# A change to a kernel

A Trainium2 kernel in raw Bass. Each change is traced through the code before it is run; then its result is given, and at the end why.

## The inputs

From the reference program:

~~~python
D_MODEL = 1024
BATCH = 1
SEQ = 256
DEPTH = 2
PLE_DIM = 256
SC_WIDTH = 512
SC_CONV = 3
GLA_HEADS = 4
GLA_DK = 64
GLA_DV = 128
GLA_GATE_RANK = 16
GLA_TAU = 16.0
GLA_CHUNK = 64
MLA_HEADS = 4
MLA_NOPE = 128
MLA_ROPE = 64
MLA_V = 128
MLA_Q_RANK = 256
MLA_KV_RANK = 128
ROPE_THETA = 10000.0
Q_BLOCK = 128
N_GROUPS = 8
EXPERTS_PER_GROUP = 8
N_EXPERTS = N_GROUPS * EXPERTS_PER_GROUP
TOP_K = 2
EXPERT_HIDDEN = 256
MOE_BLOCK = 128
DN_ALPHA = (2 * DEPTH) ** 0.25
DN_BETA = (8 * DEPTH) ** -0.25
LN_EPS = 1e-5
RMS_EPS = 1e-6
GLA_QK = GLA_HEADS * GLA_DK
GLA_VW = GLA_HEADS * GLA_DV
MLA_QK = MLA_NOPE + MLA_ROPE
MLA_VW = MLA_HEADS * MLA_V
IN_SPLIT_SIZES = (SC_WIDTH, SC_WIDTH, SC_WIDTH,
                  GLA_QK, GLA_QK, GLA_VW, GLA_GATE_RANK, GLA_VW,
                  MLA_Q_RANK, MLA_KV_RANK, MLA_ROPE,
                  D_MODEL, D_MODEL, D_MODEL)
BR_WIDTH = SC_WIDTH + GLA_VW + MLA_VW
kernel_name = "hybrid_conv_gla_mla_hmoe_deepnorm"
~~~

The reference program's inputs, by name, type and shape:

~~~text
x: float32 [1, 256, 1024]
p: float32 [2, 1, 256, 256]
positions: int32 [1, 256]
ln0_g: float32 [1024]
ln0_b: float32 [1024]
w_in: float32 [2, 1024, 6608]
w_conv: float32 [2, 3, 512]
w_gla_gate: float32 [2, 16, 256]
b_gla_gate: float32 [2, 256]
gla_norm_g: float32 [2, 128]
mla_q_norm_g: float32 [2, 256]
mla_kv_norm_g: float32 [2, 128]
w_uq: float32 [2, 256, 768]
w_ukv: float32 [2, 128, 1024]
w_br: float32 [2, 1536, 1024]
w_o: float32 [2, 1024, 1024]
ln1_g: float32 [2, 1024]
ln1_b: float32 [2, 1024]
w_grp: float32 [2, 1024, 8]
b_grp: float32 [2, 8]
w_exp: float32 [2, 1024, 8, 8]
b_exp: float32 [2, 8, 8]
w_gate: float32 [2, 64, 1024, 256]
w_up: float32 [2, 64, 1024, 256]
w_down: float32 [2, 64, 256, 1024]
ln2_g: float32 [2, 1024]
ln2_b: float32 [2, 1024]
w_ple_gate: float32 [2, 1024, 1024]
b_ple_gate: float32 [2, 1024]
w_ple_up: float32 [2, 256, 1024]
ln3_g: float32 [2, 1024]
ln3_b: float32 [2, 1024]
~~~

## The kernel

This version passes the check below. Parts that the changes do not touch are left out, as marked.

~~~python
from contextlib import ExitStack
import numpy as np
import concourse.bass as bass
from concourse import mybir
F32 = mybir.dt.float32
I32 = mybir.dt.int32
U32 = mybir.dt.uint32
ALU = mybir.AluOpType
ACT = mybir.ActivationFunctionType
AX = mybir.AxisListType
D, SEQ, DEPTH, PLE = 1024, 256, 2, 256
T, K = SEQ // 128, D // 128
SC, GH, DK, DV, LR, CH = 512, 4, 64, 128, 16, 64
TAU = 16.0
MH, NOPE, ROPE, MV, QR, KVR = 4, 128, 64, 128, 256, 128
NG, EPG, NE, HID = 8, 8, 64, 256
ALPHA = float((2 * DEPTH) ** 0.25)
LN_EPS, RMS_EPS = 1e-5, 1e-6
SCALE = float((NOPE + ROPE) ** -0.5)
NLG = NG + NE
C_B, C_C, C_X = 0, SC, 2 * SC
C_QK = 3 * SC
C_V = C_QK + 2 * GH * DK
C_LR = C_V + GH * DV
C_R = C_LR + LR
C_LAT = C_R + GH * DV
LAT = QR + KVR + ROPE
C_GATE = C_LAT + LAT
RING = 12
SLOT = 2048
GROUPS = NE // 4
OVER = 16
ALLG = GROUPS + OVER // 4
ROUND = 2
JOBS = ["xT0_lo", "xT0_hi", "xT1_lo", "xT1_hi", "lat", "grP", "gqk", "vecT", "glr", "z", "latT", "krT", "gvQ",
# ... lines 36 to 42 stand in the diff
    JOBS += [f"gate_{_b}P", f"gate_{_b}Q", f"br_{_b}0", f"br_{_b}1"]
    if _b == "a":
        JOBS += ["ybT"]
JOBS += ["mT0_lo", "mT0_hi", "mT1_lo", "mT1_hi", "wo00", "wo01", "wo10", "wo11", "x1T0_lo", "x1T0_hi", "none", "none", "logit0", "x1T1_lo", "x1T1_hi", "none",
         "none", "rank", "none", "none", "none", "none", "acc0", "acc1"]
JOBS += ["pu0", "pTr", "x2T0_hi", "pu1", "pg00", "x2T0_lo", "x2T1_hi", "pg10", "none", "x2T1_lo", "pg11", "none",
         "none", "pg01", "none", "none"]
assert len(JOBS) % 4 == 0
JOBS_OF = [len([j for j in JOBS[p::4] if j != "none"]) for p in range(4)]
UNITS = ["lat0", "lat1", "gr0", "gr1", "gqk0", "gqk1", "gv0", "gv1", "uq", "ukv", "ab0", "ab1", "ac0", "ac1",
         "ax0", "ax1"]
for _b in BRANCHES:
    UNITS += [f"gate_{_b}00", f"gate_{_b}10", f"gate_{_b}11", f"gate_{_b}01", f"wbr_{_b}0", f"wbr_{_b}1"]
UNITS += ["wo_00", "wo_01", "wo_10", "wo_11", "ln1"]
MOE0 = len(UNITS)
MOE_UNITS = ALLG * 12
TAIL = ["p", "pup", "pgw00", "pgw01", "pgw10", "pgw11", "bple", "ln2", "ln3"]
TAIL0 = MOE0 + MOE_UNITS
PER_LAYER = TAIL0 + len(TAIL)
OVERG = OVER // 4
MID = GROUPS // 2
SIG, MERGED, EARLY, LATE, XSLOT = RING + 1, RING, RING + 2, RING + 8, RING + 9
SLOTS = RING + 10
def plan():
    order, last, landings, over_landings, layers = list(range(RING)), {}, {}, {}, []
    last[order[-1]], landings[order[-1]] = 0, 1
    for L in range(DEPTH):
        r = [order[(MOE0 + i) % RING] for i in range(RING)]
        gate = [[EARLY + 1, EARLY + 2, EARLY + 5, r[0]], [r[6], LATE, SIG, MERGED]]
        up = [r[1:5], r[7:11]]
        down = [[EARLY, EARLY + 3, EARLY + 4, r[5]], [r[11], XSLOT, EARLY + 4, r[5]]]
        slots = [order[q % RING] for q in range(MOE0)]
        for s in range(ALLG):
            slots += gate[s % 2] + up[s % 2] + down[s % 2]
        slots += [r[0], r[1], r[2], r[3], r[6], r[7], r[8], r[9], r[10]]
        prev, land, over = [], [], []
        for i in range(RING, SLOTS):
            last[i] = None
        for q, slot in enumerate(slots):
            prev.append(last.get(slot))
            last[slot] = 1 + L * PER_LAYER + q
            table = over_landings if MOE0 + 12 * MID <= q < MOE0 + 12 * (MID + OVERG) else landings
            table[slot] = table.get(slot, 0) + 1
            land.append(landings.get(slot, 0))
            over.append(over_landings.get(slot, 0))
        carried = order[-1]
        order = [r[4], r[5], r[11], r[0], r[1], r[2], r[3], r[6], r[7], r[8], r[9], r[10]]
        layers.append(dict(slots=slots, prev=prev, land=land, over=over, carried=carried))
    return layers
PLAN = plan()
SMALL_LOADS = 17
IDLE = {"first LayerNorm": 3, "first x": 1, "first xT": 1, "router": 0, "second LayerNorm": 6}
ROUND_LINKS, OVER_LINKS, TABLE_LINKS = 0, 0, 15
PAIRS = (MID - 2) // 2
def build(nc, a):
    ctx = ExitStack()
    with ctx:
        def sb(name, shape, dt=F32):
            return ctx.enter_context(nc.sbuf_tensor(name, shape, dt))
        def sem(name):
            return ctx.enter_context(nc.semaphore(name))
        ring = sb("ring", [128, RING, SLOT])
        x = sb("x", [128, T, D])
        xT = sb("xT", [128, K, SEQ])
        ident = sb("ident", [128, 128])
        gmask = sb("gmask", [128, 128], I32)
        smask = sb("smask", [128, 128])
        tri = sb("tri", [128, 128])
        ones = sb("ones", [128, 128])
        iota = sb("iota", [128, NE])
        iota32m = sb("iota32m", [128, 7])
        cos = sb("cos", [128, T, ROPE // 2])
        sin = sb("sin", [128, T, ROPE // 2])
        pads = sb("pads", [128, 2560])
        qpad = pads[:, 0:1024].rearrange("p (h n) -> p h n", h=GH)
        ATm = pads[:, 1024:2048].rearrange("p (t h n) -> p t h n", t=T, h=GH)
        krp = pads[:, 2048:2560].rearrange("p (t i n) -> p t i n", t=T, i=2)
        mats = sb("mats", [128, 1288])
        wlr = mats[:, 0:128].rearrange("p (k n) -> p k n", k=K)
        gnorm = mats[:, 128:256]
# ... lines 123 to 132 left out
        rstd = sb("rstd", [128, T])
        NS = 19592
        S = sb("scratch", [128, NS])
# ... lines 136 to 151 left out
        merged = v2(oM, T, D)
# ... lines 153 to 250 left out
        ring_free = sem("ring_free")
# ... lines 252 to 256 left out
        ln0_full, lnT_ready, xfinal = sem("ln0_full"), sem("lnT_ready"), sem("x_final")
# ... lines 258 to 332 left out
        def once(eng, name, L):
            if name in DVE_STEPS:
                eng.wait_ge(dve_steps, len(DVE_STEPS) * L + DVE_STEPS.index(name) + 1)
            else:
                eng.wait_ge(ev[name], L + 1)
        def alone(eng):
            eng.sem_inc(passed, 1)
# ... lines 340 to 346 left out
        def xT_turn(L, rnd, t):
            return 6 * L + 2 * rnd + t + 1
        def power(L, what, t=0):
            return {"ln0": 1 + t, "lat": 3 + 8 * L, "o": 4 + 8 * L, "ln1": 5 + 8 * L + t, "ln2": 7 + 8 * L + t,
# ... lines 351 to 353 left out
        def _(sp):
# ... lines 355 to 357 left out
            def wait_slot(q, L):
                slot, prev = PLAN[L]["slots"][q], PLAN[L]["prev"][q]
                if prev is not None:
                    sp.wait_ge(ring_free, prev + 1)
# ... lines 362 to 370 left out
                elif slot >= RING:
                    reader = unit_pos("wbr_b1" if slot == LATE else f"gate_{BRANCHES[-1]}01")
                    sp.wait_ge(ring_free, 1 + L * PER_LAYER + reader + 1)
# ... lines 374 to 400 left out
            for L in range(DEPTH):
                for q, name in enumerate(UNITS):
                    if q == 4:
                        if L == 0:
                            sp.dma_start(slot_ap(PLAN[0]["carried"]), a["ln0"].rearrange("g d -> (g d)").unsqueeze(0)
                                         .to_broadcast([128, 2 * D])).then_inc(landed[PLAN[0]["carried"]], 16)
# ... lines 407 to 415 left out
                    elif name.startswith("gate_"):
                        c0 = C_GATE + D * BROW[name[5]] + 512 * int(name[6])
# ... lines 418 to 422 left out
                    elif name == "ln1":
                        issue(q, L, a["ln1"][L:L + 1, :, :].rearrange("l g d -> l (g d)")
                              .to_broadcast([128, 2 * D]), slot_ap(PLAN[L]["slots"][q]))
                def load(q, n, experts, arrived, step=None, skipped=0):
                    slot, w = PLAN[L]["slots"][q + n], (a["w_gate"], a["w_up"], a["w_down"])[n // 4]
                    if skipped:
                        sp.wait_ge(ring_free, PLAN[L]["prev"][q + n] + 1 - skipped)
                    elif step is None:
                        wait_slot(q + n, L)
                    else:
                        sp.wait_ge(ring_free, step + (PLAN[L]["prev"][q + n] + 1))
# ... lines 434 to 471 left out
                with sp.Else():
                    load_part(MID, GATE_UP, None, 12 * OVERG)
                    load_part(MID - 1, DOWN_HI)
                    sp.sem_inc(ring_free, 12 * OVERG)
                    for q in range(MOE0 + 12 * MID, MOE0 + 12 * (MID + OVERG)):
                        sp.sem_inc(over_landed[PLAN[L]["slots"][q]], 16)
# ... lines 478 to 484 left out
                for i, name in enumerate(TAIL):
                    q = TAIL0 + i
                    if name in ("ln2", "ln3"):
                        issue(q, L, a[name][L:L + 1, :, :].rearrange("l g d -> l (g d)")
                              .to_broadcast([128, 2 * D]), slot_ap(PLAN[L]["slots"][q]))
                    elif name == "p":
                        rows_unit(q, L, a["p"], 0, T, 0, PLE)
                    elif name == "pup":
                        rows_unit(q, L, a["w_ple_up"], 0, 2, 0, D)
                    elif name.startswith("pgw"):
                        rows_unit(q, L, a["w_ple_gate"], 512 * int(name[4]), 4, 512 * int(name[3]), 512)
                    elif name == "bple":
                        issue(q, L, a["b_ple_gate"][L:L + 1, :].to_broadcast([128, D]),
                              slot_ap(PLAN[L]["slots"][q])[:, 0:D])
# ... lines 499 to 505 left out
        def _(pool):
            for sm in (*free, x_ready):
                pool.sem_inc(sm, 1)
# ... lines 509 to 531 left out
            def rsqrt_of_norm(L, what, t, n):
                pool.wait_ge(power_in, n)
                rsqrt(rstd[:, t:t + 1], mv[:, t, 1:2], LN_EPS, power(L, what, t))
# ... lines 535 to 561 left out
        def _(pe):
# ... lines 563 to 600 left out
            pending = [0]
            def pe_release(n):
                pending[0] += n
            def flush(ins):
                if pending[0]:
                    ins.then_inc(ring_free, pending[0])
                    pending[0] = 0
            def product(out, lhsT, rhs, more=False, signal=None):
# ... lines 609 to 613 left out
                if signal is not None:
                    ins.then_inc(signal, 1)
# ... lines 616 to 623 left out
            def transposes_of_x(prefix, rnd, L, t):
                for n, part in enumerate(("lo", "hi")):
                    name = f"{prefix}{t}_{part}"
                    start_job(name, L)
                    if n == 0:
                        pe.wait_ge(x_ready, xT_turn(L, rnd, t) + 1)
# ... lines 630 to 661 left out
            for L in range(DEPTH):
# ... lines 663 to 676 left out
                pe.wait_ge(xfinal, xT_turn(L, 0, 1))
# ... lines 678 to 827 left out
                once(pe, "t4_cx_ready", L)
# ... lines 829 to 860 left out
                once(pe, "u_ready", L)
# ... lines 862 to 923 left out
                        start_job(f"br_{b}{t}", L)
                    for k in range(4):
                        ins = mm(half(f"br_{b}{t}", h), yT[b][:, k, 128 * t:128 * t + 128], w[:, k, :],
                                 start=(k == 0), stop=(k == 3))
                        if k == 0:
                            flush(ins)
                    if h == 1:
                        end_job(f"br_{b}{t}", ins)
                def merged_transposes(t):
                    pe.wait_ge(merged_ready, 2 * L + t + 1)
                    for n, part in enumerate(("lo", "hi")):
                        name = f"mT{t}_{part}"
                        start_job(name, L)
                        for kk in range(4):
                            k = 4 * n + kk
                            ins = pe.transpose(half(name, 0)[:, kk * 128:kk * 128 + 128],
                                               merged[:, t, k * 128:k * 128 + 128], ident[:, :])
                            if kk == 0:
                                flush(ins)
                        end_job(name, ins)
                for n, b in enumerate(BRANCHES):
                    gate(n, b)
                    if b == "a":
                        once(pe, "ya_ready", L)
                    else:
                        wait_read(pe, {"b": "ybT", "c": "yc"}[b], L)
                    branch(b, 0, 0)
                    branch(b, 0, 1)
                    branch(b, 1, 0)
                    if n == len(BRANCHES) - 1:
                        merged_transposes(0)
                    branch(b, 1, 1)
                    pe_release(2)
                    if b == "a":
                        yb_transposes()
                wo = [f"wo_{n}{i}" for n in range(2) for i in range(2)]
                wait_xT("mT", L, 0)
                tm_quarter("wo00", wo, xT, L, 0, 0)
                merged_transposes(1)
                tm_quarter("wo01", wo, xT, L, 0, 1)
                wait_xT("mT", L, 1)
                def mixed_transposes(t, n):
                    name = f"x1T{t}_{('lo', 'hi')[n]}"
                    start_job(name, L)
                    pe.wait_ge(mixed, 4 * L + 2 * t + n + 1)
                    for kk in range(4):
                        k = 4 * n + kk
                        ins = pe.transpose(half(name, 0)[:, kk * 128:kk * 128 + 128],
                                           x[:, t, k * 128:k * 128 + 128], ident[:, :])
                        if kk == 0:
                            flush(ins)
                    end_job(name, ins)
                def logits(t, n):
                    wait_read(pe, f"x1T{t}_{('lo', 'hi')[n]}", L)
                    if (t, n) == (0, 0):
                        start_job("logit0", L)
                    out = half("logit0", 0) if t == 0 else half("rank", 1)
                    for k in range(4 * n, 4 * n + 4):
                        ins = mm(out[:, 0:NLG], x1T[t][:, k, :], wr[:, k, :], start=(k == 0), stop=(k == K - 1))
                        if k == 0:
                            flush(ins)
                    if (t, n) == (0, 1):
                        end_job("logit0", ins)
                    elif n == 1:
                        ins.then_inc(second_logits, 1)
                def rank_of_first_tile():
                    start_job("rank", L)
                    once(pe, "asg0_ready", L)
                    r = half("rank", 0)
                    mm(r[:, 0:NE], tri[:, :], asg[:, 0, :], start=True, stop=True, skip_group_check=True)
                    mm(r[:, NE:3 * NE], ones[:, :], asg[:, 0, :].unsqueeze(1).to_broadcast([128, 2, NE]),
                       start=False, stop=False, skip_group_check=True).then_inc(first_rank, 1)
                def first_tile_mixed():
                    mixed_transposes(0, 0)
                    mixed_transposes(0, 1)
                tm_quarter("wo10", wo, xT, L, 1, 0, {3: first_tile_mixed})
                pe_release(2)
                logits(0, 0)
                logits(0, 1)
                tm_quarter("wo11", wo, xT, L, 1, 1, {3: lambda: mixed_transposes(1, 0), 6: rank_of_first_tile})
# ... lines 1004 to 1014 stand in the diff
                mixed_transposes(1, 1)
                logits(1, 1)
                once(pe, "alpha_ready", L)
                begin_acc(0)
                def gather_of_first_tile():
                    wait_read(pe, "logit0", L)
                    pe.wait_ge(first_P, L + 1)
                    once(pe, "xp0_ready", L)
                    for k in range(K):
                        mm(ps[:, k // 4, (k % 4) * 128:(k % 4) * 128 + 128], xT[:, k, 0:128], Psel[0][:, 0, :],
                           start=(k % 4 == 0), stop=False, skip_group_check=True)
                def gather_of_second_tile(c):
                    pe.wait_ge(P_ready, c)
                    once(pe, "xp_ready", L)
                    for k in range(K):
                        if k == 4:
                            once(pe, "xp_high_ready", L)
                        ins = mm(ps[:, k // 4, (k % 4) * 128:(k % 4) * 128 + 128], xT[:, k, 128:256], Psel[0][:, 1, :],
                                 start=False, stop=True, skip_group_check=True)
                        if k == 3:
                            ins.then_inc(gathered_low, 1)
                    ins.then_inc(gathered, 1)
                gather_of_first_tile()
                keep_clock(ps[:, 7, :].rearrange("p (a n) -> p a n", a=4), IDLE["router"])
                once(pe, "asg_ready", L)
                r = half("rank", 0)
                mm(r[:, NE:2 * NE], tri[:, :], asg[:, 1, :], start=False, stop=True, skip_group_check=True)
                end_job("rank", mm(r[:, 2 * NE:3 * NE], ones[:, :], asg[:, 1, :], start=False, stop=True,
                                   skip_group_check=True))
                pe_release(1)
                begin_acc(1).then_inc(ev["acc_begun"], 1)
                def slot_of(s, n, arrived, count, step):
                    q = MOE0 + 12 * s + n
                    turn = 16 * PLAN[L][count][q]
                    slot = PLAN[L]["slots"][q]
                    pe.wait_ge(arrived[slot], turn if isinstance(step, int) else step * (16 if n < 10 else 32) + turn)
                    return slot_ap(slot)
                def gather(c, pb):
                    pe.wait_ge(P_ready, c)
                    for k in range(K):
                        for t in range(T):
                            ins = mm(ps[:, k // 4, (k % 4) * 128:(k % 4) * 128 + 128], xT[:, k, 128 * t:128 * t + 128],
                                     Psel[pb][:, t, :], start=(t == 0), stop=(t == T - 1))
                        if k == 3:
                            ins.then_inc(gathered_low, 1)
                    ins.then_inc(gathered, 1)
                def gather_taken(c):
                    pe.wait_ge(xg_a, c)
                    pe.wait_ge(xg_d, c)
                def gate_up(s, arrived, count, step=0, first=False, between=None, taken=None):
                    for i in range(2):
                        w = [slot_of(s, 4 * i + j, arrived, count, step).rearrange("p (k n) -> p k n", k=K)
                             for j in range(4)]
                        for k in range(K):
                            if taken is not None and i == 0 and k % 4 == 0:
                                pe.wait_ge(xg_a if k == 0 else xg_d, taken)
                            for j in range(4):
                                ins = mm(ps[32 * j:32 * j + 32, 2, i * 256:i * 256 + 256],
                                         xgT[:, k, 32 * j:32 * j + 32], w[j][:, k, :],
                                         start=(k == 0), stop=(k == K - 1))
                                if i == 0 and k == 0 and j == 0 and not first:
                                    ins.then_inc(ring_free, 1)
                                if i == 1 and k == K - 1 and j == 2:
                                    ins.then_inc(ring_free, 3)
                        if i == 0:
                            ins.then_inc(ring_free, 4)
                            if between is not None:
                                between()
                    ins.then_inc(h_full, 1)
                def hidden_transposes(c):
                    pe.wait_ge(h_ready, c)
                    for cc in range(2):
                        ins = pe.transpose(ps[:, 3, 128 * cc:128 * cc + 128], hperm[:, cc, :], ident[:, :])
                        if cc == 0:
                            ins.then_inc(ring_free, 1)
                    ins.then_inc(ht_full, 1)
                def weight_transposes(c, pb):
                    pe.wait_ge(ht_ready, c)
                    pe.wait_ge(weights_ready, c)
                    for t in range(T):
                        ins = pe.transpose(ps[:, 3, 256 + 128 * t:384 + 128 * t], Pw[pb][:, t, :], ident[:, :])
                    ins.then_inc(pwt_full, 1)
                def down(s, arrived, count, step=0):
                    w = [slot_of(s, 8 + j, arrived, count, step).rearrange("p (c n) -> p c n", c=2) for j in range(4)]
                    for n in range(2):
                        for cc in range(2):
                            for j in range(4):
                                ins = mm(ps[32 * j:32 * j + 32, n, :], hT[:, cc, 32 * j:32 * j + 32],
                                         w[j][:, cc, n * 512:n * 512 + 512], start=(cc == 0), stop=(cc == 1))
                                if n == 1 and cc == 1 and j == 2:
                                    ins.then_inc(ring_free, 3)
                    ins.then_inc(y_full, 1)
                def combine(c, alone_behind=False, ends=False):
# ... lines 1108 to 1110 left out
                    for t in range(T):
                        for n in range(2):
                            ins = mm(half(f"acc{t}", n), PwT[:, 128 * t:128 * t + 128],
                                     ysb[:, n * 512:n * 512 + 512], start=False, stop=True, skip_group_check=True)
                            if alone_behind and t == 0 and n == 0:
                                ins.then_inc(ring_free, 1)
# ... lines 1117 to 1179 left out
                with pe.Else():
                    pe.drain()
                    for sm in (gathered_low, gathered, pwt_full, h_full, ht_full, y_full, combined):
                        pe.sem_inc(sm, OVERG)
# ... lines 1184 to 1214 left out
        def _(act):
# ... lines 1216 to 1224 left out
            act.sem_inc(x_begun, 1)
# ... lines 1226 to 1243 left out
            for L in range(DEPTH):
# ... lines 1245 to 1325 left out
                def permuted(t, k0, k1):
                    act.wait_ge(xfinal, xT_turn(L, 1, t))
# ... lines 1328 to 1379 left out
                with act.Else():
                    act.drain()
                    for sm in (xg_a, silu_ready, ht_ready, y_ready):
                        act.sem_inc(sm, OVERG)
# ... lines 1384 to 1402 left out
        def _(dve):
# ... lines 1404 to 1407 left out
            def signal(name, ins):
                ins.then_inc(ev[name], 1)
            def alone_inc(s_):
                dve.sem_inc(s_, 1)
# ... lines 1412 to 1415 left out
            def normalise_x(src, L, what, t):
                dve.wait_ge(power_out, power(L, what, t))
                dve.tensor_scalar(x[:, t, :], src[:, t, :], mv[:, t, 0:1], rstd[:, t:t + 1],
                                  ALU.subtract, ALU.mult).then_inc(x_ready, 1)
            def gain_and_bias(v, L, rnd, t):
                dve.wait_ge(x_ready, xT_turn(L, rnd, t) + 1)
                link(dve.tensor_tensor(x[:, t, :], x[:, t, :], v[:, 0, :], ALU.mult))
                dve.tensor_tensor(x[:, t, :], x[:, t, :], v[:, 1, :], ALU.add).then_inc(xfinal, 1)
                dve.wait_ge(xfinal, xT_turn(L, rnd, t))
            def rows(slot):
                return slot_ap(slot).rearrange("p (g d) -> p g d", g=2)
            def rows_of(name, L):
                return unit(name, L).rearrange("p (g d) -> p g d", g=2)
            def rows_ln3(L):
                return rows_of("ln3", L - 1) if L else rows(PLAN[0]["carried"])
# ... lines 1431 to 1467 left out
            signal("ang_ready", ins)
            for L in range(DEPTH):
# ... lines 1470 to 1476 left out
                def all_x_sums(out, name):
# ... lines 1478 to 1480 left out
                    signal(name, dve.tensor_tensor(out[3], x12, out[1], ALU.subtract))
# ... lines 1482 to 1509 left out
                signal("kr_ready", ins)
# ... lines 1511 to 1515 left out
                signal("lat_normed", ins)
# ... lines 1517 to 1524 left out
                signal("ws_rv_ready", dve.tensor_tensor(r1, r1, r0, ALU.subtract))
# ... lines 1526 to 1541 left out
                signal("zabs_ready", ins)
# ... lines 1543 to 1546 left out
                for i in range(2):
                    for c in range(4):
                        o = slice(64 * c, 64 * c + 64)
# ... lines 1550 to 1553 left out
                signal("bcum_ready", ins)
# ... lines 1555 to 1559 left out
                signal("router_sums_ready", dve.tensor_reduce(router_sums[:, NLG:2 * NLG], wr.rearrange("p k n -> p n k"),
# ... lines 1561 to 1564 left out
                signal("ktF_ready", ins)
                dve.tensor_tensor(ke, qk[:, 2:4, :], E2, ALU.mult)
                for h in range(GH):
                    o = slice(64 * (h % 2), 64 * (h % 2) + 64)
                    ins = dve.tensor_tensor(qpad[o, h, :], qk[o, h // 2, :], E1[o, h // 2, :], ALU.mult)
                signal("gla_in_ready", ins)
# ... lines 1571 to 1575 left out
                signal("vg_ready", dve.tensor_tensor(vg[:, 0, :], rs_t[1], half("gvQ", 0), ALU.add))
                wait_full(dve, "gvQ", L)
                signal("rs_ready", dve.tensor_tensor(rs_t[1], rs_t[1], half("gvQ", 1), ALU.add))
# ... lines 1579 to 1595 left out
                signal("qr_ready", ins)
# ... lines 1597 to 1603 left out
                ins = dve.scalar_tensor_tensor(wr, sums[:, NLG:2 * NLG].unsqueeze(1).to_broadcast([128, K, NLG]),
                                               -1.0 / D, wr, ALU.mult, ALU.add)
# ... lines 1606 to 1613 left out
                signal("ws_cx_ready", dve.tensor_tensor(x0, x1, x0, ALU.subtract))
# ... lines 1615 to 1625 left out
                def mask_and_max(t, name, sct, n):
# ... lines 1627 to 1636 left out
                    signal(f"max{t}_ready", ins)
                def normalise(t, sct, n):
# ... lines 1639 to 1642 left out
                    signal(f"soft{t}_ready", ins)
# ... lines 1644 to 1667 left out
                signal("t2_cx_ready", dve.tensor_tensor(c0, x1, t1_cx, ALU.subtract))
# ... lines 1669 to 1701 left out
                signal("t4_cx_ready", dve.tensor_tensor(c1, c1, c0, ALU.subtract))
# ... lines 1703 to 1713 left out
                signal("u_ready", dve.tensor_tensor(cx[:, 1, :], cx[:, 1, :], cx_u, ALU.mult))
# ... lines 1715 to 1726 left out
                signal("ya_ready", dve.tensor_tensor(yaT, yaT, ac, ALU.mult))
# ... lines 1728 to 1735 left out
                        for h in range(GH):
                            ins = dve.scalar_tensor_tensor(rs[:, t, h, :], half("glao", t)[:, h * 128:h * 128 + 128],
                                                           st[:, 40 + 4 * t + h:41 + 4 * t + h], rs[:, t, h, :],
                                                           ALU.mult, ALU.mult)
                    done("glao", ins)
                def read(n, i, ins):
                    ins.then_inc(product_read, 1)
                    dve.wait_ge(product_read, 3 * (3 * L + n) + i)
                def summed(ins):
                    ins.then_inc(gate_summed, 1)
                def wait_product(n, i):
                    dve.wait_ge(product_full, 5 * (3 * L + n) + i)
                for n, b in enumerate(BRANCHES):
                    pa, pb = half(f"gate_{b}P", 0), half(f"gate_{b}P", 1)
                    pc, pd = half(f"gate_{b}Q", 0), half(f"gate_{b}Q", 1)
                    u2, g11 = sig[:, 1, 0, :], sig[:, 1, 1, :]
                    wait_product(n, 1)
                    read(n, 1, dve.tensor_copy(u2, pa))
                    weight_sum(n, b, 2)
                    wait_product(n, 2)
                    link(dve.tensor_tensor(u2, u2, pb, ALU.add))
                    if n == 0:
                        wait_full(dve, "glao", L)
                        x_sums(False)
                    wait_full(dve, f"gate_{b}P", L)
                    weight_sum(n, b, 3)
                    if n == 0:
                        norm_gain()
                    wait_product(n, 3)
                    read(n, 2, dve.tensor_tensor(g11, u2, pc, ALU.add))
                    if n == 0:
                        attention_out()
                    wait_product(n, 4)
                    read(n, 3, dve.tensor_tensor(g11, g11, pd, ALU.add))
                    alone_inc(gate_summed)
                    if n + 1 < len(BRANCHES):
                        weight_sum(n + 1, BRANCHES[n + 1], 0)
                        weight_sum(n + 1, BRANCHES[n + 1], 1)
                    wait_product(n, 5)
                    summed(dve.tensor_tensor(sig[:, 0, 1, :], u2, pc, ALU.add))
                    wait_full(dve, f"gate_{b}Q", L)
                    ins = dve.tensor_tensor(u2, u2, pd, ALU.add)
                    done(f"gate_{b}Q", ins)
                    wait_read(dve, f"gate_{b}Q", L)
                    alone_inc(gate_summed)
                    for t in range(T):
                        name = f"br_{b}{t}"
                        wait_full(dve, name, L)
                        dve.wait_ge(sig_ready, 2 * (3 * L + n) + t + 1)
                        sg = sig[:, t, :, :].rearrange("p h n -> p (h n)")
                        if n == 0:
                            ins = dve.tensor_tensor(merged[:, t, :], sg, pair(name), ALU.mult)
                            done(name, ins)
                            wait_read(dve, name, L)
                        else:
                            ins = dve.tensor_tensor(sg, sg, pair(name), ALU.mult)
                            done(name, ins)
                            wait_read(dve, name, L)
                            link(dve.tensor_tensor(merged[:, t, :], merged[:, t, :], sg, ALU.add))
                        alone_inc(sig_used)
                        if n == len(BRANCHES) - 1:
                            alone_inc(merged_ready)
                            wait_full(dve, f"mT{t}_hi", L)
                            done(f"mT{t}_hi", dve.tensor_copy(xT[:, 4:8, 128 * t:128 * t + 128],
                                                              half(f"mT{t}_hi", 0).rearrange("p (k n) -> p k n", k=4)))
                def residual(t, n):
                    name, o = f"wo{t}{n}", slice(512 * n, 512 * n + 512)
                    wait_full(dve, name, L)
                    ins = dve.scalar_tensor_tensor(x[:, t, o], x[:, t, o], ALPHA, half(name, 0), ALU.mult, ALU.add)
                    ins.then_inc(mixed, 1)
                    dve.wait_ge(mixed, 4 * L + 2 * t + n + 1)
                    alone_inc(free[job(name)[0]])
                    ln_stats(x, t, n)
                def centre_and_gain(t):
                    wait_unit(dve, "ln1", L)
                    for part in ("lo", "hi"):
                        wait_full(dve, f"x1T{t}_{part}", L)
                    dve.wait_ge(power_in, 6 * L + t + 3)
                    dve.scalar_tensor_tensor(x[:, t, :], x[:, t, :], mv[:, t, 0:1], rows_of("ln1", L)[:, 0, :],
                                             ALU.subtract, ALU.mult).then_inc(x_ready, 1)
# ... lines 1816 to 1823 stand in the diff
                    else:
                        signal(name, ins)
                        once(dve, name, L)
                def select(t):
                    dve.wait_ge(power_out, power(L, "ln1", t))
                    if t == 0:
                        wait_full(dve, "logit0", L)
                        done("logit0", dve.scalar_tensor_tensor(lg[:, 0, :], half("logit0", 0)[:, 0:NLG], rstd[:, 0:1],
                                                                br[:, :], ALU.mult, ALU.add))
                        wait_read(dve, "logit0", L)
                    else:
                        dve.wait_ge(second_logits, L + 1)
                        link(dve.scalar_tensor_tensor(lg[:, 1, :], half("rank", 1)[:, 0:NLG], rstd[:, 1:2],
                                                      br[:, :], ALU.mult, ALU.add))
                    alone(dve)
                    link(dve.max(rt[:, t, 0:8], lg[:, t, 0:NG]))
                    dve.tensor_scalar(rt[:, t, 16:17], rt[:, t, 0:1], -1.0, None, ALU.mult)
                    signalled("gmax_ready", t, dve.max_index(idx[:, t, :], rt[:, t, 0:8], lg[:, t, 0:NG]))
                    link(dve.tensor_copy(rt[:, t, 20:21], idx[:, t, 0:1]))
                    link(dve.tensor_scalar(rt[:, t, 32:40], iota[:, 0:NG], rt[:, t, 20:21], None, ALU.is_equal))
                    o = by_group[:, t, :, :]
                    link(dve.tensor_tensor(o, lg[:, t, NG:NLG].rearrange("p (g e) -> p e g", e=EPG),
                                           rt[:, t, 32:40].unsqueeze(1).to_broadcast([128, EPG, NG]), ALU.mult))
                    link(dve.tensor_reduce(rt[:, t, 48:56], o, AX.X, ALU.add))
                    alone(dve)
                    link(dve.max(rt[:, t, 8:16], rt[:, t, 48:56]))
                    alone(dve)
                    dve.max_index(idx[:, 2 + t, :], rt[:, t, 8:16], rt[:, t, 48:56])
                    signalled("dtop_ready", t, dve.tensor_tensor(rt[:, t, 18:19], rt[:, t, 9:10], rt[:, t, 8:9], ALU.subtract))
                    link(dve.tensor_copy(rt[:, t, 21:23], idx[:, 2 + t, 0:2]))
                    link(dve.scalar_tensor_tensor(rt[:, t, 25:27], rt[:, t, 20:21].to_broadcast([128, 2]), float(EPG),
                                                  rt[:, t, 21:23], ALU.mult, ALU.add))
                    link(dve.tensor_scalar(asg[:, t, :], iota[:, :], rt[:, t, 25:26], None, ALU.is_equal))
                    ins = dve.scalar_tensor_tensor(asg[:, t, :], iota[:, :], rt[:, t, 26:27], asg[:, t, :],
                                                   ALU.is_equal, ALU.add)
                    signal(("asg0_ready", "asg_ready")[t], ins)
                def rank(t):
                    if t == 0:
                        dve.wait_ge(first_rank, L + 1)
                    else:
                        wait_full(dve, "rank", L)
                    link(dve.scalar_tensor_tensor(rankx[:, t, 0:NE], half("rank", 0)[:, t * NE:t * NE + NE], 1.0,
                                                  asg[:, t, :], ALU.add, ALU.mult))
                    link(dve.tensor_scalar(rankx[:, t, 0:NE], rankx[:, t, 0:NE], 1.0, None, ALU.subtract))
                def one_hot(t, col, pb):
                    o = Psel[pb][:, t, :].rearrange("p (j r) -> p j r", j=4)
                    iota_b = iota[:, 0:32].unsqueeze(1).to_broadcast([128, 4, 32])
                    return dve.tensor_tensor(o, rankx[:, t, col].unsqueeze(2).to_broadcast([128, 4, 32]), iota_b,
                                             ALU.is_equal)
                residual(0, 0)
                residual(0, 1)
                moments(0)
                centre_and_gain(0)
                scale_and_bias(0)
                residual(1, 0)
                select(0)
                once(dve, "asg0_ready", L)
                rank(0)
                one_hot(0, slice(0, 4), 0).then_inc(first_P, 1)
                residual(1, 1)
                moments(1)
                centre_and_gain(1)
                select(1)
                scale_and_bias(1)
                once(dve, "asg_ready", L)
                rank(1)
                one_hot(1, slice(0, 4), 0).then_inc(P_ready, 1)
                done("rank", dve.tensor_copy(cnt, half("rank", 0)[:, 2 * NE:3 * NE]))
                dve.memset(rankx[:, :, NE + OVER:NR], -1.0)
                dve.memset(wx[:, :, NE + OVER:NR], 0.0)
                wait_read(dve, "rank", L)
                dve.wait_ge(P_ready, L * ALLG + 1)
                def build_P(col, pb, n):
                    for t in range(T):
                        ins = one_hot(t, col, pb)
                    ins.then_inc(P_ready, 1)
                    dve.wait_ge(P_ready, n)
                def weigh_P(col, pb):
                    for t in range(T):
                        ins = dve.tensor_tensor(Pw[pb][:, t, :].rearrange("p (j r) -> p j r", j=4),
# ... lines 1904 to 1917 left out
                weigh_P(slice(0, 4), 0)
                def table():
# ... lines 1920 to 1929 left out
                    signal("table_ready", dve.tensor_scalar(oe[:, 0:OVER], ov[:, 0, :], float(NE - 1), None, ALU.min))
# ... lines 1931 to 1952 left out
                def count_overfull():
# ... lines 1954 to 1957 left out
                    signal("over_ready", dve.tensor_copy(oe[:, OVER:OVER + 1], cum[:, 0:1]))
                def section(s0, m0):
                    c0 = L * ALLG + s0
                    take_gather(c0 + 1)
                    build_P(slice(4 * m0 + 4, 4 * m0 + 8), 1, c0 + 2)
                    weigh_P(slice(4 * m0 + 4, 4 * m0 + 8), 1)
# ... lines 1964 to 2005 left out
                with dve.Else():
                    dve.drain()
                    for sm, n in ((P_ready, 1), (weights_ready, 1), (xg_d, 1), (pwt_ready, 1), (y_high, 1), (h_ready, 1)):
                        dve.sem_inc(sm, n * OVERG)
                    dve.sem_inc(dve_chain, TABLE_LINKS)
                    dve.sem_inc(ev["table_ready"], 1)
                ch.base, ch.c = start + TABLE_LINKS + OVERG * OVER_LINKS, 0
                build_P(slice(4 * MID, 4 * MID + 4), 0, L * ALLG + MID + OVERG + 1)
                weigh_P(slice(4 * MID, 4 * MID + 4), 0)
# ... lines 2015 to 2020 left out
                for t in range(T):
                    dve.wait_ge(power_out, power(L, "ln2", t))
                    ins = dve.tensor_scalar(x[:, t, :], pair(f"acc{t}"), mv[:, t, 0:1], rstd[:, t:t + 1],
                                            ALU.subtract, ALU.mult)
                    ins.then_inc(x_ready, 1)
                    dve.wait_ge(x_ready, xT_turn(L, 2, t) + 1)
                    dve.sem_inc(free[job(f"acc{t}")[0]], 1)
# ... lines 2028 to 2030 left out
                for t in range(T):
                    gain_and_bias(rows_of("ln2", L), L, 2, t)
                wait_unit(dve, "bple", L)
                wait_read(dve, "pu1", L)
                def ple(t, n):
                    o, name = slice(512 * n, 512 * n + 512), f"pg{t}{n}"
# ... lines 2037 to 2042 left out
                def last_ple():
                    wait_full(dve, "pg11", L)
                    for i in range(2):
                        c = slice(256 * i, 256 * i + 256)
# ... lines 2047 to 2052 left out
                    for i in range(2):
                        c = slice(256 * i, 256 * i + 256)
# ... lines 2055 to 2059 left out
                def final_norm(t):
# ... lines 2061 to 2064 left out
                    for n in range(2):
                        o = slice(512 * n, 512 * n + 512)
                        dve.scalar_tensor_tensor(x[:, t, o], x[:, t, o], rstd[:, t:t + 1], v[:, 1, o],
# ... lines 2068 to 2087 left out
def kernel(**inputs):
# ... lines 2089 to 2091 left out
    lay = {
# ... lines 2093 to 2095 left out
        "w_exp": arr["w_exp"].reshape(DEPTH, D, NE), "b_exp": arr["b_exp"].reshape(DEPTH, NE),
        "w_gate": arr["w_gate"].reshape(DEPTH * NE, D, HID), "w_up": arr["w_up"].reshape(DEPTH * NE, D, HID),
        "w_down": arr["w_down"].reshape(DEPTH * NE, HID, D),
# ... lines 2099 to 2107 left out
    aps["out"] = nc.dram_tensor("out", (1, SEQ, D), F32, kind="ExternalOutput").ap()
# ... lines 2109 to 2111 left out
~~~

## The check

Each version is built for the chip and then run in the instruction-level simulator with its race detector on. The run must end, and the outputs must be finite and agree with the reference within bounds. A version can fail by a data race, a semaphore race, a deadlock, NaN or inf, wrong values, a read of memory that it has not written, or a refusal by the build. The simulator fills memory that was never written with NaN and refuses most reads of bytes that still belong to an earlier tile.

## Change 1, to the kernel above

~~~diff
--- before.py
+++ after.py
@@ -36,7 +36,7 @@
         "gvR", "qn", "qr", "kn", "vv", "ktT", "ab", "qrT", "AT", "sc0", "kv0", "kv2", "sc1", "cxP", "cxQ", "pT0", "pT1",
         "glao", "uT", "yc", "none", "none"]
 DVE_STEPS = ["xs_rv_ready", "first_r", "ws_rv_ready", "vg_ready", "rs_ready", "xs_cx_ready", "ws_cx_ready", "t2_cx_ready",
-             "t4_cx_ready", "u_ready"]
+             "t4_cx_ready", "u_ready", "x1_half"]
 BRANCHES = ("a", "c", "b")
 BROW = {"a": 0, "b": 1, "c": 2}
 for _b in BRANCHES:
@@ -1004,11 +1004,19 @@
                 pe_release(2)
                 def begin_acc(t):
                     start_job(f"acc{t}", L)
-                    pe.wait_ge(xfinal, xT_turn(L, 1, t))
+                    if t == 0:
+                        pe.wait_ge(xfinal, xT_turn(L, 1, t))
                     for n in range(2):
+                        if t == 1:
+                            if n == 0:
+                                once(pe, "x1_half", L)
+                            else:
+                                pe.wait_ge(xfinal, xT_turn(L, 1, t))
+                                pe.sem_inc(ring_free, pending[0])
+                                pending[0] = 0
                         ins = mm(half(f"acc{t}", n), alpha_ident, x[:, t, 512 * n:512 * n + 512],
                                  start=True, stop=True, skip_group_check=True)
-                        if n == 0:
+                        if (t, n) == (0, 0):
                             flush(ins)
                     return ins
                 logits(1, 0)
@@ -1816,8 +1824,12 @@
                 def scale_and_bias(t):
                     dve.wait_ge(x_ready, xT_turn(L, 1, t) + 1)
                     dve.wait_ge(power_out, power(L, "ln1", t))
-                    dve.scalar_tensor_tensor(x[:, t, :], x[:, t, :], rstd[:, t:t + 1], rows_of("ln1", L)[:, 1, :],
-                                             ALU.mult, ALU.add).then_inc(xfinal, 1)
+                    for c in ((slice(0, D),) if t == 0 else (slice(0, 512), slice(512, D))):
+                        ins = dve.scalar_tensor_tensor(x[:, t, c], x[:, t, c], rstd[:, t:t + 1],
+                                                       rows_of("ln1", L)[:, 1, c], ALU.mult, ALU.add)
+                        if c.stop < D:
+                            signal("x1_half", ins)
+                    ins.then_inc(xfinal, 1)
                 def signalled(name, t, ins):
                     if t == 0:
                         link(ins)
~~~

### Trace

1. The diff, hunk by hunk.
 - `DVE_STEPS` gains an eleventh name, `"x1_half"`, at the end. This touches semaphore `dve_steps` and the factor `len(DVE_STEPS)`.
 - `begin_acc(t)`: for t = 1 the single `xfinal` wait becomes `once(pe, "x1_half", L)` before n = 0 and the `xfinal` wait before n = 1. The attached flush is replaced, for t = 1, by `pe.sem_inc(ring_free, pending[0])`. It touches `x[:, 1, :]`, the two halves of `acc1` and `ring_free`.
 - `scale_and_bias(1)` becomes two DVE instructions on columns 0:512 and 512:1024. The first signals `x1_half` and the last increments `xfinal`.

2. Count on `dve_steps`. `once` waits for `len(DVE_STEPS) * L + index + 1`. For L = 0 `u_ready` stays 10 and `x1_half` is 11. For L = 1 `xs_rv_ready` becomes 12, `u_ready` 21 and `x1_half` 22. Does the program order of the signals match the list? `signal("u_ready", ...)` stands before the branch loop, and `scale_and_bias(1)` runs after `select(1)`, much later. The next signal on the semaphore is `xs_rv_ready` of layer 1. For t = 0 the tuple is `(slice(0, D),)`, so `c.stop < D` is false and nothing is signalled. For t = 1 the slice ending at 512 signals once and the one ending at 1024 does not. That gives eleven increments per layer, so the twelfth comes from layer 1 and no wait can be met by another step's increment. The construction of `ev` is left out. The printed `once` selects by membership in `DVE_STEPS`, which now includes the name; whether `ev` is filled from that list is not printed.

3. `xfinal` count. `ins.then_inc(xfinal, 1)` is outside the loop, so each tile still adds one, on its last instruction. `xT_turn(L, 1, 1)` is 4 for L = 0 and 10 for L = 1, as before. Does the increment on the second half also cover the first? The Trainium skill's page on PSUM states that the VectorE queue is strict FIFO, and the printed code uses the same form: the `qpad` loop signals `gla_in_ready` only on its last head. A reader such as `permuted(1, ...)`, which waits for `xfinal`, therefore gets both halves.

4. The two DVE instructions themselves. Each reads `x[:, 1, c]`, `rstd[:, 1:2]` and `rows_of("ln1", L)[:, 1, c]`, all [128, 512], and writes `x[:, 1, c]` in place. The producer of `x` is `centre_and_gain(1)`, closed by the retained `x_ready` wait. The producer of `rstd` is closed by the retained `power_out` wait. The halves share no bytes, so no link between them is needed. Operands start at partition 0 in SBUF and are fp32, so they are legal for VectorE.

5. PE reading while DVE writes. Does the n = 0 matmul read bytes that DVE is still writing? It reads `x[:, 1, 0:512]` after `x1_half`; the DVE instruction possibly still running writes `x[:, 1, 512:1024]`. The sets are disjoint. The n = 1 matmul reads 512:1024 after `xfinal`. Both reads are closed by their own waits. A later overwrite of `x` is behind `acc_begun`, which stays on the n = 1 matmul; that matmul completes after the n = 0 one, since the Trainium skill says matmuls complete in program order.

6. The flush for t = 0. `(t, n) == (0, 0)` is the same instruction as before. At that point `pending` is 0: the `pe_release(2)` at line 1004 is flushed by the k = 0 matmul of `logits(1, 0)`, and `mixed_transposes(1, 1)` finds nothing pending.

7. The release for t = 1. Immediately before the call stands `pe_release(1)`, so `pending[0]` is 1 and `sem_inc(ring_free, 1)` replaces an increment of 1 on the n = 0 matmul. The last entry of `UNITS` before `MOE0` is `ln1`, whose readers are `centre_and_gain` and `scale_and_bias` on DVE. Moving the release onto the n = 0 matmul would have preceded the second half's read; here it stands after `pe.wait_ge(xfinal, xT_turn(L, 1, 1))`, which follows both reads of `ln1`. SP's overwrite of that slot is thus ordered DVE, `xfinal`, PE, `ring_free`, SP. `pending[0] = 0` follows, so the unit is not released twice.

8. Can the bare `sem_inc` overtake an earlier `ring_free` increment? The Trainium skill's PSUM page warns that a sequencer-only instruction waits only for dispatch of prior engine instructions, not for completion. The n = 0 matmul of `acc1` now carries no `ring_free` increment. The latest earlier one is on the first matmul of `logits(1, 0)`. `logits(1, 1)` ends with `second_logits`, `select(1)` on DVE waits for it and then signals `asg_ready`, and PE executes `once(pe, "asg_ready", L)` before this point. Since matmuls complete in order, that earlier increment has landed. The gathers, rank matmuls and `begin_acc(0)` in between release nothing. The next increments belong to matmuls in `gate_up`, issued after the `sem_inc`. The order of the count is kept.

9. Neighbours of the `sem_inc`: is it a false completion signal for a PE read of ring data? The one unit released is `ln1`, which PE does not read. The ring units that PE read earlier (`wo_*`) were released through matmuls. So completion of the n = 0 `acc1` matmul does not matter to SP's reload of the `ln1` slot.

10. Deadlock. PE now blocks first on `x1_half`, which needs `select(1)` done on DVE plus the tile-1 `x_ready` and `power_out`. `select(1)` needs `second_logits`, issued by PE earlier. Both DVE halves come before `once(dve, "asg_ready", L)`, and neither needs `acc1`, the end of the rank job or the `ring_free` release. The `ln1` load was already waited for in `centre_and_gain`. No cycle arises. `start_job("acc1", L)` keeps its place after `end_job("rank", ...)`, so bank turns do not move.

11. PSUM. n = 0 and n = 1 write `half("acc1", 0)` and `half("acc1", 1)`, each 512 fp32 columns, one bank each, with `start=True`. The added waits between them put no new writer in either bank. Link counts such as `TABLE_LINKS` are untouched, because neither new DVE instruction uses `link`.

12. Weighing. No fault was followed to a failure. The riskiest new access is SP's reload of the `ln1` slot behind the unattached `ring_free` increment. It is closed by `pe.wait_ge(xfinal, xT_turn(L, 1, t))` just above it, and the earlier count is closed by `asg_ready`. The remaining uncertainty is the unprinted definition of `ev`. The forecast is that the version passes.

Verdict before the run: it passes the check (chance of passing: 88 in 100).

### Result

The version passed the check. It also gave the right result on a Trainium2 chip.

## Why change 1 passed

A near version failed with a data race:

~~~text
RaceCondition: Single-core race (core 0)
WRITE(ring) without proper synchronization with prior op READ(ring) which is DVE instruction #258, but this WRITE is only synchronized with DVE instructions through #257. The current op is SDMA packets on HWDGE queue of SP (qSPDynamicHW) engines 0,1,2,3,4,5,6,7,8,9,10,11,12,13,14,15 (#77 on engine 0).
[cut]
~~~

From that version to this one:

~~~diff
--- before.py
+++ after.py
@@ -1013,7 +1013,9 @@
                             else:
                                 pe.wait_ge(xfinal, xT_turn(L, 1, t))
+                                pe.sem_inc(ring_free, pending[0])
+                                pending[0] = 0
                         ins = mm(half(f"acc{t}", n), alpha_ident, x[:, t, 512 * n:512 * n + 512],
                                  start=True, stop=True, skip_group_check=True)
-                        if n == 0:
+                        if (t, n) == (0, 0):
                             flush(ins)
                     return ins
~~~

The weak place is the release of the `ln1` slot. `pe_release(1)` leaves `pending[0]` at 1 just before `begin_acc(1)`, and SP reloads a slot once `ring_free` reaches its count. Both halves of `scale_and_bias(1)` read `rows_of("ln1", L)[:, 1, c]`, but the n = 0 matmul now waits only for `x1_half`, which the first half signals.

In the near version `if n == 0: flush(ins)` attached the release to that matmul. `ring_free` could then rise while the second DVE half was still reading the slot. The message fits: a DMA on SP's queue writes `ring`, unordered with the read of "DVE instruction #258" and synchronized only "through #257". Likely #257 is the first half and #258 the second; the message names the tensor and the instruction ids, not the lines.

The passing version flushes only at `(t, n) == (0, 0)` and, for t = 1, runs `pe.sem_inc(ring_free, pending[0])` after `pe.wait_ge(xfinal, xT_turn(L, 1, t))`. `xfinal` is incremented by the last half, so the chain is DVE, `xfinal`, PE, `ring_free`, SP. The deciding rule comes from the code: a slot whose last reader is on another engine than the one that releases it may be released only after that reader has been waited for. Before the change, one `xfinal` wait preceded both matmuls and covered the single read.

The trace in hindsight. Step 7 decided it: it names the early release on the n = 0 matmul as the danger and closes it with the `xfinal` wait. Step 8 rightly tests the sequencer-only increment against earlier `ring_free` increments and closes it through `asg_ready`.

Step 4 is false in one detail: it calls all three operands [128, 512], but `rstd` is `[128, T]`, so `rstd[:, 1:2]` is a [128, 1] scalar per partition. Its conclusion does not depend on this. Step 2 rested on the left-out definition of `ev`, and said so; the clean build and run settle that `signal("x1_half", ins)` and `once` work. Step 5 names `acc_begun` as the guard of later writes to `x`; its waiters are not printed. The chip's correct result does not by itself prove the order.

To carry over. When a producer's instruction is split so that a consumer can start on the first part, check every buffer release attached to that consumer: it must still follow the last part's reads of the released buffer.
